# A change to a kernel

A Trainium2 kernel in raw Bass. Each change is traced through the code before it is run; then its result is given, and at the end why.

## The inputs

From the reference program:

~~~python
D_MODEL = 1024
BATCH = 1
SEQ = 512
DEPTH = 1
GRID_W = 64
CTX_LEN = 256
N_MIXERS = 4
EPS = 1e-6
N_MOD = 6
FNET_GROUPS = 4
FNET_GROUP_DIM = D_MODEL // FNET_GROUPS
NA_HEADS = 16
NA_HEAD_DIM = D_MODEL // NA_HEADS
NA_WIN_ROWS = 8
NA_WIN_COLS = 16
SG_CHUNK = 128
SG_GROUPS = 4
SG_DIM = D_MODEL
SG_GROUP_DIM = SG_DIM // SG_GROUPS
ATT_HEADS = 16
ATT_KV_HEADS = 4
ATT_GROUP = ATT_HEADS // ATT_KV_HEADS
ATT_HEAD_DIM = D_MODEL // ATT_HEADS
ATT_Q_BLOCK = 128
ROPE_THETA = 10000.0
FFN_DIM = 2816
FFN_CONV = 3
MIX_WIDTH = D_MODEL
RWKV_WIDTH = MIX_WIDTH // 2
POOL_WIDTH = MIX_WIDTH - RWKV_WIDTH
HEAD_SIZE = 64
N_HEADS = RWKV_WIDTH // HEAD_SIZE
D_DECAY_LORA = max(32, int(round(1.8 * RWKV_WIDTH ** 0.5 / 32)) * 32)
D_AAA_LORA = max(32, int(round(1.8 * RWKV_WIDTH ** 0.5 / 32)) * 32)
D_GATE_LORA = max(32, int(round(0.6 * RWKV_WIDTH ** 0.8 / 32)) * 32)
POOL_WINDOWS = (2, 4, 8, 16)
N_POOL_GROUPS = len(POOL_WINDOWS)
RWKV_COLS = sum(SPLIT_SIZES[:6])
def setup_inputs(seed=0):
    out = dict(first_inputs(seed))
    for name, value in second_inputs(seed + 1).items():
        if name != "x":
            out[name + "_2"] = value
    return out
def setup_inputs(seed=0):
    import zlib
    import numpy as np
    out = dict(_drawn_inputs(seed))
    spreads = {}
    factors = {'b_mod': 4.217,
     'g_norm_mix': 8.0,
     'g_norm_ffn': 7.515,
     'b_ffn_conv': 38.191,
     'w_lora_up_2': 7.835,
     'a0_2': 4.908,
     'ln_b_2': 8.0,
     'k_k_2': 3.08}
    for name, (base, spread) in spreads.items():
        noise = np.random.default_rng([zlib.crc32(name.encode()), seed]).standard_normal(out[name].shape)
        drawn = base * np.exp(spread * noise) if base else spread * noise
        out[name] = jnp.asarray(drawn.astype(out[name].dtype))
    for name, factor in factors.items():
        out[name] = (out[name] * factor).astype(out[name].dtype)
    return out
~~~

## The kernel

This version passes the check below. Parts that the changes do not touch are left out, as marked.

~~~python
from contextlib import ExitStack
import numpy as np
import concourse.bass as bass
from concourse import mybir
P = 128
T = 512
D = 1024
KT = D // P
F = 2816
FT = F // P
TT_ = T // P
FG = 256
# ... lines 13 to 17 left out
HS = 64
PAIRS = RW // P
CH = 64
NCH = T // CH
# ... lines 22 to 26 left out
WINDOWS = (2, 4, 8, 16)
PADW = 16
LEVELS = ()
SB = 32
NSYS = 2 * NCP
# ... lines 32 to 34 left out
IN_STARTS = [IN_FIRST[name] + P * p for name, p in IN_ORDER]
# ... lines 36 to 44 left out
U_IN = U_DN1 + FT
U_OUT = U_IN + len(IN_STARTS)
U_UP2 = U_OUT + KT
# ... lines 48 to 52 left out
HALF = T // 2
# ... lines 54 to 85 left out
def turn_of(which):
    return STATS.index(which) + 1
def wm_places():
    last, turns, res = {}, {}, []
    for i in range(6 * KT):
        if i < 2 * KT:
            n = i % 7
        elif i < 5 * KT:
            n = MID_SLOTS[(i - 2 * KT) % len(MID_SLOTS)]
        else:
            n = 15 + i % 4
        flag = n if n < 15 else n - 12
        turns[flag] = turns.get(flag, 0) + 1
        res.append((n, flag, turns[flag], last.get(n)))
        last[n] = i
    return res
class Buffers:
    def __init__(self, bank, AA, MBR, MK, G1, BT, KT, VT, GH, MT, TT, X, S, RP):
        self.bank, self.AA, self.MBR, self.MK, self.G1, self.BT, self.KT, self.VT = bank, AA, MBR, MK, G1, BT, KT, VT
        self.GH, self.MT, self.TT, self.X, self.S, self.RP = GH, MT, TT, X, S, RP
        self.W = AA[:, :, :].rearrange("q (c h g) k -> q c h (g k)", c=NCP, h=2)
PE_STEPS = (["tV", "tA", "K", "LR", "AV", "G1", "tB", "tK", "W", "GH", "MT", "N", "S1", "RO"]
            + [f"S{c}" for c in range(2, NCH - 1)] + ["Y", "var", "bc"])
VE_STEPS = ["KA", "KR", "LR", "AVb", "G1b", "tK", "Wb", "GHb", "MT", "RP", "y", "inv", "yn"]
AC_STEPS = (["tV", "tA", "AVa", "G1a", "tB", "Wa", "GHa", "S0", "S1", "bias"] + [f"S{c}" for c in range(2, NCH - 1)]
            + ["sq", "sd", "wide"])
PO_STEPS = ["X", "X next", "sum", "out"]
CLEARS = ("TT0", "X0", "TT1", "X1", "MT0", "MT1")
Y_ORDER = [(0, 7), (1, 2), (0, 1), (1, 4), (0, 3), (1, 6), (0, 5), (0, 2), (1, 1), (0, 4), (1, 3), (0, 6), (1, 5), (1, 7)]
def crossed(c, half):
    return half ^ (c & 1)
def place_of(c, half):
    return 2 * crossed(c, half) + c // 2
def cleared_through(name):
    return CLEARS.index(name) + 1
def systems_of(tile, pair):
    half = tile[:, pair // 2 * 2 * NSYS:(pair // 2 + 1) * 2 * NSYS, :].rearrange("q (h p c) t -> q p h c t", h=2, p=2)
    return half[:, pair % 2, :, :, :]
def at(steps, pair, name):
    return pair // 2 * len(steps) + steps.index(name) + 1
def pool_at(pair, name):
    return pair // 2 + 1 if name == "X" else pair // 2 * 2 + PO_STEPS.index(name) + 1
BEFORE_MIX = 3
LOW_FIRST = 5
SOLVED = 29
def in_stages(front, back, closing, order, last_order):
    for s in range(PAIRS + 1):
        turn = {"f": front(s) if s < PAIRS else closing()}
        if s:
            turn["b"] = back(s - 1)
        for who in order if s < PAIRS else last_order:
            if who in turn:
                next(turn[who], None)
        for who in ("b", "f"):
            for _ in turn.get(who, ()):
                pass
def build(nc, a_vec, a_const, a_mask, a_x, a_xt, a_cs, a_wmod, a_w, a_lora, a_pool, out):
# ... lines 143 to 146 left out
    with ExitStack() as ctx:
# ... lines 148 to 187 left out
        def mod(which, m):
            return mods[:, which * KT + m:which * KT + m + 1]
# ... lines 190 to 231 left out
        rB, rK = tiles("rB", 8, 4), tiles("rK", 12, 4)
        rV, rBonus, rG = tiles("rV", 16, 4), tiles("rBonus", 20, 4), tiles("rG", 24, 4)
        pooled = tiles("pooled", 28, 4)
        pk = [tiles(f"pk{p}", n)[:, 0, :] for p, n in enumerate((32, 33, 30, 31))]
        sq = [t[:, 0, :] for t in (tiles("sq0", 34), tiles("sq1", 35), tiles("sq2", 18), tiles("sq3", 19))]
# ... lines 237 to 258 left out
        def half_set(n, **places):
            def w(name, shape):
                return view(f"{name}{n}", shape, places[name])
            return Buffers(
                bank=4 * n, AA=w("AA", [P, 4 * NCP, HS]), MBR=w("MBR", [P, 2, NCP, CH]), MK=w("MK", [P, 2, 2, NCP, CH]),
                G1=w("G1", [P, NCP, 2, P]), BT=w("BT", [P, T]), KT=w("KT", [P, T]), VT=w("VT", [P, T]), GH=w("GH", [P, 2, NSYS, HS]),
                MT=w("MT", [P, NCH, P]), TT=w("TT", [P, NSYS, CH]), X=w("X", [P, NSYS, CH]), S=w("S", [P, NCH, HS]), RP=w("RP", [P, T]))
        sets = [half_set(0, AA=o_act, MBR=o_act + 2 * t4, MK=o_act + 3 * t4, G1=o_act + 5 * t4, BT=o_act + 7 * t4, KT=o_act + 8 * t4, VT=o_act + 9 * t4,
                         GH=o_act + 10 * t4, MT=o_act + 12 * t4, RP=o_act + 14 * t4, TT=o_hid + 36 * t4, X=o_hid + 38 * t4, S=o_hid + 40 * t4),
                half_set(1, AA=o_whi + 6 * t4, G1=o_whi + 2 * t4, MBR=o_whi, VT=o_whi + t4, MT=o_whi + 4 * t4, MK=o_wlo, GH=o_wlo + 2 * t4,
                         RP=o_wlo + 4 * t4, BT=o_wlo + 6 * t4, KT=o_wlo + 7 * t4, TT=o_hid + 37 * t4, X=o_hid + 39 * t4, S=o_hid + 41 * t4)]
        masks = sumsq[:, 0:2 * CH].rearrange("p (k t) -> p k t", t=CH)
# ... lines 271 to 275 left out
        ps = ctx.enter_context(nc.psum_tensor("ps", [P, 8, T], f32))
# ... lines 277 to 297 left out
        def step_waits(eng, p):
            def on(sems_, steps):
                return lambda name: eng.wait_ge(sems_[p % 2], at(steps, p, name))
            return on(tensor_step, PE_STEPS), on(vector_step, VE_STEPS), on(scalar_step, AC_STEPS), lambda name: eng.wait_ge(pool_step[p % 2], pool_at(p, name))
# ... lines 302 to 307 left out
        def _(sp):
# ... lines 309 to 374 left out
            for o in range(2):
                q = slice(o * CH, (o + 1) * CH)
                sp.dma_start(masks[q], a_mask[q, P:P + NMASK].rearrange("p (k t) -> p k t", t=P)[:, :, q]).then_inc(sem("loaded_masks"), 16)
            load_through(U_IN + 6, NU)
            for h in range(2):
                for m in range(KT):
                    sp.wait_ge(sem("y_out"), h * KT + m + 1)
                    sp.dma_start(out[m * P:(m + 1) * P, h * HALF:(h + 1) * HALF], act_out[:, m, h * HALF:(h + 1) * HALF]).then_inc(sem("stored"), 16)
            sp.wait_ge(sem("stored"), 16 * 2 * KT)
        @block.gpsimd
        def _(pool):
# ... lines 386 to 436 left out
            u_next = U_OUT
            def pooling(g, win):
# ... lines 439 to 451 left out
                inv = inv_count[:, g * PADW:(g + 1) * PADW]
                step(nc.gpsimd.tensor_tensor(src[:, PADW:2 * PADW], src[:, PADW:2 * PADW], inv, MUL))
                step(nc.gpsimd.tensor_tensor(src[:, 2 * PADW:], src[:, 2 * PADW:], inv[:, PADW - 1:PADW].to_broadcast([P, T - PADW]), MUL))
# ... lines 455 to 469 left out
            for p in range(PAIRS):
                pool.wait_ge(sem("removed"), p + 1)
                nc.gpsimd.tensor_tensor(rK[:, p, :], rBonus[:, p, :], rK[:, p, :], MUL).then_inc(sem("key_in"), 1)
            low_through(U_IN + 12, U_OUT)
# ... lines 474 to 480 left out
            pool.wait_ge(unit_used, U_OUT)
            cleared(sets[0].MT)
            cleared(sets[1].MT)
            n_step = [0, 0]
            def did(p, name, ins):
                n_step[p % 2] += 1
                assert pool_at(p, name) == n_step[p % 2]
                ins.then_inc(pool_step[p % 2], 1)
                pool.wait_ge(pool_step[p % 2], pool_at(p, name))
            def second_factor(p):
                b = sets[p % 2]
                if p >= 2:
                    pool.wait_ge(tensor_step[p % 2], at(PE_STEPS, p - 2, "W"))
                pool.wait_ge(sem("tri_read"), p // 2 + 1)
                pool.wait_ge(sem("cleared"), len(CLEARS))
                for e in (0, 2):
                    r = slice(e * SB, (e + 1) * SB)
                    ins = nc.gpsimd.tensor_copy(b.X[r, :, SB:CH].rearrange("q (h c) t -> q h c t", h=2), systems_of(off, p)[r])
# ... lines 499 to 501 left out
            def gated(p):
                pool.wait_ge(scalar_step[p % 2], at(AC_STEPS, p, "bias"))
                pool.wait_ge(vector_step[p % 2], at(VE_STEPS, p, "yn"))
                did(p, "sum", nc.gpsimd.tensor_tensor(rB[:, p, :], rB[:, p, :], rBonus[:, p, :], ADD))
                did(p, "out", nc.gpsimd.tensor_tensor(rG[:, p, :], rB[:, p, :], rG[:, p, :], MUL))
            def out_low(name):
                nonlocal u_next
                pool.wait_ge(tensor_step[1], at(PE_STEPS, PAIRS - 1, name))
                low(u_next, u_next % RING)
                u_next += 1
            second_factor(0)
            second_factor(1)
            pool.wait_ge(sem("tri_done"), 1)
            pool.wait_ge(sem("in_read"), len(IN_ORDER))
            for b_ in (pool_b, pool_c):
                n_chain[0] += 1
                nc.gpsimd.memset(b_[:, 0:PADW], 0.0).then_inc(sem("pool_chain"), 1)
                pool.wait_ge(sem("pool_chain"), n_chain[0])
            for g in range(len(WINDOWS)):
                pooling(g, WINDOWS[g])
            second_factor(2)
            second_factor(3)
            gated(0)
            gated(1)
# ... lines 526 to 533 stand in the diff
            for h in range(2):
                x = slice(h * HALF, (h + 1) * HALF)
                for m in range(1, KT - h):
                    pool.wait_ge(f2["nx_sq"], h * KT + m + 1)
                    if m > 1:
                        pool.wait_ge(f2["nx_sum"], h * (KT - 1) + m - 1)
                    nc.gpsimd.tensor_tensor(sumsq[:, x], sq_buf[:, 0, x] if m == 1 else sumsq[:, x], sq_buf[:, m, x], ADD).then_inc(f2["nx_sum"], 1)
        @block.scalar
        def _(act):
            def after(s, n):
                act.wait_ge(s, n)
            def high(u, slot, turn, first=False):
                act.wait_ge(raw_full[slot], 16 * (turn + 1))
                if not first:
                    act.wait_ge(unit_used, u - RING + 1)
                nc.scalar.activation(w_hi[:, slot, :], raw[:, slot, :], ACT.Copy).then_inc(hi_done, 1)
            def high_n(u):
                if u < NU:
                    high(u, u % RING, u // RING, u < RING)
            n_chain = [0]
# ... lines 554 to 560 left out
            for t in range(TT_):
                after(sem(f"loaded_x{t}"), 16)
                chain(nc.scalar.activation(junk[:, :], x_tok[:, t, :], ACT.Square, accum_out=x_ss[:, t:t + 1]))
# ... lines 564 to 568 left out
            high_n(0)
# ... lines 570 to 592 left out
            high_n(1)
# ... lines 594 to 607 left out
            high_n(2)
            for t in range(4, KT):
                f_high(t)
            high_n(3)
            def squares(s_new, s_sq, m, dst, ready=None):
# ... lines 613 to 615 left out
                nc.scalar.activation(dst, xT[:, m, :], ACT.Square).then_inc(s_sq, 1)
            def x0_square(m):
                squares(sem("x0_new"), sem("x0_sq"), m, sumsq[:, :] if m == 0 else sq_buf[:, m, :])
            for m in range(KT):
                high_n(U_FNET + m + AHEAD)
# ... lines 621 to 624 left out
            def root(which):
                after(sem("stat"), turn_of(which))
                nc.scalar.activation(rstd[:, :], ps[:, 6, :], ACT.Sqrt, bias=v("eps"), scale=1.0 / D).then_inc(sem("sd"), 1)
            high_n(U_UP0 + AHEAD)
# ... lines 629 to 635 left out
            def ffn(stage, u_up, u_dn):
# ... lines 637 to 656 left out
                for kt in range(FT - LAST_KT + RING - AHEAD):
                    high_n(u_dn + kt + AHEAD)
# ... lines 659 to 662 left out
            def next_input(s, m, g):
                if m == KT - 1:
                    high_n(U_IN + 1)
                after(s["x_new"], m + 1)
                nc.scalar.activation(act_hi[:, m, :], xT[:, m, :], ACT.Copy, scale=v(g, m)).then_inc(s["nx_hi"], 1)
                nc.scalar.activation(sq_buf[:, m, :], xT[:, m, :], ACT.Square).then_inc(s["nx_sq"], 1)
                if m == KT - 1:
                    high_n(U_IN + AHEAD - 1)
# ... lines 671 to 674 left out
            for m in range(KT):
                if m == KT - 1:
                    high_n(U_UP1 + 1)
                after(s0["x_new"], m + 1)
                nc.scalar.activation(act_hi[:, m, :], xT[:, m, :], ACT.Copy, scale=g_both[:, m:m + 1]).then_inc(s0["nx_hi"], 1)
                nc.scalar.activation(sq_buf[:, m, :], xT[:, m, :], ACT.Square).then_inc(s0["nx_sq"], 1)
                if m == KT - 1:
                    high_n(U_UP1 + AHEAD - 1)
            after(sem("stat"), turn_of("f0"))
            nc.scalar.activation(sumsq[:, :], ps[:, 6, :], ACT.Sqrt, bias=v("eps"), scale=1.0 / D).then_inc(sem("sd"), 1)
            after(sem("mid_ms"), 1)
            nc.scalar.activation(rstd[:, :], rstd[:, :], ACT.Sqrt).then_inc(sem("sd"), 1)
# ... lines 687 to 701 left out
            def decay_gates(p):
# ... lines 703 to 705 left out
                nc.scalar.activation(rB[:, p, :], ps[:, b + 1, :], ACT.Sigmoid, bias=v("a0", p)).then_inc(sem("za_read"), 1)
            def key_gain(p):
                after(sem("za_read"), p + 1)
                nc.scalar.activation(rBonus[:, p, :], rB[:, p, :], ACT.Identity, bias=one_minus_ka[:, p:p + 1], scale=v("k_a", p)).then_inc(sem("key_gain"), 1)
            def exponentials(p):
                after(sem("cs_ready"), p + 1)
                chain(nc.scalar.activation(pchunk[:, p, :], rR[:, p, CH - 1:T:CH], ACT.Exp, scale=-KAPPA))
                nc.scalar.activation(rK[:, p, :], rR[:, p, :], ACT.Exp, scale=KAPPA)
                nc.scalar.activation(rA[:, p, :], rA[:, p, :], ACT.Exp, scale=-KAPPA).then_inc(sem("exps"), 1)
                nc.scalar.activation(rR[:, p, :], rR[:, p, :], ACT.Exp, scale=-KAPPA).then_inc(sem("exps"), 1)
            def key_square(p):
                in_new("k", p)
                nc.scalar.activation(sq[p], pk[p], ACT.Square, scale=v("k_k", p)).then_inc(sem("sq_ready"), 1)
# ... lines 719 to 721 left out
            def widen(p):
                after(sem("nr_inv"), 1)
                nc.scalar.activation(sq[p].rearrange("q (s k) -> q s k", k=HS), norms[:, p, :].unsqueeze(2).to_broadcast([P, NSYS, HS]), ACT.Copy).then_inc(sem("nr_wide"), 1)
# ... lines 725 to 727 left out
            def tri_out(pp):
                after(sem("tri_mm"), 2 * pp + 2)
                src = ps[:, 4 + 2 * pp:6 + 2 * pp, :].rearrange("q h (n t) -> q h n t", t=CH)
# ... lines 731 to 738 left out
                for e in range(2):
                    r = slice(e * CH, e * CH + SB)
                    for x in range(2):
                        q = slice(crossed(x, e) * CH, crossed(x, e) * CH + SB)
                        ins = nc.scalar.activation(off[r, dst, :].rearrange("q (h n x) t -> q h n x t", h=2, x=2)[:, :, :, x, :],
                                                   src[q, :, :, SB:CH].rearrange("q h (n x) t -> q h n x t", x=2)[:, :, :, x, :], ACT.Copy)
                ins.then_inc(sem("tri_read"), 1)
            for i in range(len(IN_STARTS)):
                if U_IN + i + AHEAD < U_OUT:
                    high_n(U_IN + i + AHEAD)
# ... lines 749 to 769 left out
                    own_share(name, p, {"wa": wa[:, 0, :], "gx": gx[:, 0, :], "k": pk[p], "r": rt[:, p % 2, :], "v": rV[:, p, :]}[name])
                if i == 0:
                    in_new("wa")
                    nc.scalar.activation(wa[0:32, 0, :], wa[0:32, 0, :], ACT.Tanh).then_inc(sem("wa_ready"), 1)
                if i == 1:
                    in_new("gx")
                    nc.scalar.activation(gx[:, 0, :], gx[:, 0, :], ACT.Sigmoid).then_inc(sem("g_in"), 1)
                if i == 3:
                    key_square(0)
                if i == 4:
                    key_gain(0)
                    gate_out(0)
                    gate_out(1)
                    key_square(1)
                    key_gain(1)
                if i == 5:
                    key_gain(2)
                    key_gain(3)
                    key_square(2)
                    key_square(3)
# ... lines 790 to 802 stand in the diff
                b = sets[p % 2]
                def did(name, ins):
                    n_step[p % 2] += 1
                    assert at(AC_STEPS, p, name) == n_step[p % 2], name
                    ins.then_inc(scalar_step[p % 2], 1)
                def copy(name, dst, bank, *pattern, **sizes):
                    pe_did(name)
                    src = ps[:, b.bank + bank, :]
                    did(name, nc.scalar.activation(dst, src.rearrange(*pattern, **sizes) if pattern else src, ACT.Copy))
                return pe_did, ve_did, b, did, copy
            def front(p):
                pe_did, ve_did, b, did, copy = pair(p)
# ... lines 815 to 826 stand in the diff
                yield
                copy("tB", b.BT[:, :], 2)
                yield
                pe_did("W")
                did("Wa", nc.scalar.activation(b.W[:, 0:2, :, :], ps[:, b.bank + 2, :].rearrange("q (c h t) -> q c h t", c=2, h=2), ACT.Copy))
                yield
                pe_did("GH")
                did("GHa", nc.scalar.activation(b.GH[:, :, 0:4, :], ps[:, b.bank, :].rearrange("q (s g k) -> q g s k", s=4, g=2), ACT.Copy))
            def back(p):
                pe_did, ve_did, b, did, copy = pair(p)
                def state(c):
                    pe_did("N" if c == 0 else f"S{c}")
                    o = c // 2 * HS
                    did(f"S{c}", nc.scalar.activation(b.S[:, c, :], ps[:, b.bank + 2 + c % 2, o:o + HS], ACT.Copy, scale=pchunk[:, p, c:c + 1]))
                state(0)
                yield
                state(1)
                act.wait_ge(sem("prep"), p + 1)
                did("bias", nc.scalar.activation(rBonus[:, p, :], rBonus[:, p, :], ACT.Identity, bias=v("ln_b", p)))
                yield
# ... lines 847 to 854 stand in the diff
                yield
                ve_did("inv")
                did("wide", nc.scalar.activation(rK[:, p, :].rearrange("q (s k) -> q s k", k=HS), norms[:, p, :].unsqueeze(2).to_broadcast([P, NSYS, HS]), ACT.Copy))
            def mix_hi(p):
                nc.scalar.activation(act_hi[:, p, :], rG[:, p, :], ACT.Copy).then_inc(sem("mix_hi"), 1)
            def pool_hi(g):
                after(sem("pool_mm"), g + 1)
                nc.scalar.activation(act_hi[:, PAIRS + g, :], ps[:, g, :], ACT.Copy, scale=v("pool_scale", g)).then_inc(sem("pool_hi"), 1)
            def closing():
                assert U_OUT % RING == 3
# ... lines 865 to 870 stand in the diff
                act.wait_ge(pool_step[1], pool_at(PAIRS - 3, "out"))
                mix_hi(1)
# ... lines 873 to 892 stand in the diff
                squares(sem("x2_new"), sem("x2_sq"), m, sumsq[:, :] if m == 0 else sq_buf[:, m, :])
            def x2_high(m):
                after(sem("act_free"), m + 1)
                after(sem("x2_new"), m + 1)
                nc.scalar.activation(act_hi[:, m, :], xT[:, m, :], ACT.Copy, scale=v("g_ffn2", m)).then_inc(sem("x2_hi"), 1)
            for m in range(KT - 1):
                if m:
                    high_n(U_OUT + m + AHEAD)
                x2_square(m)
            for m in range(KT):
                if m == 2:
                    high_n(U_OUT + KT - 1 + AHEAD)
                x2_high(m)
            x2_square(KT - 1)
            root("x2")
            ffn(2, U_UP2, U_DN2)
            s2 = ffn_sems(2)
            def y_root(h):
                after(sem("y_stat"), h + 2)
# ... lines 912 to 917 left out
            for h in range(2):
                x = slice(h * HALF, (h + 1) * HALF)
                for m in range(KT):
                    after(s2["x_new"], h * KT + m + 1)
                    nc.scalar.activation(sq_buf[:, m, x], xT[:, m, x], ACT.Square).then_inc(s2["nx_sq"], 1)
# ... lines 923 to 928 left out
        def _(ve):
# ... lines 930 to 1048 left out
            def inverse(which, name=None):
                after(sem("sd"), turn_of(which))
# ... lines 1051 to 1062 left out
            def ffn(stage, u_up):
# ... lines 1064 to 1100 left out
                if stage == 1:
                    ve.wait_ge(sem("sd"), turn_of("f0"))
# ... lines 1103 to 1108 left out
            def next_x(stage, scale, g):
# ... lines 1110 to 1134 left out
                if stage == 0:
# ... lines 1136 to 1140 left out
                    after(sem("sd"), turn_of("f0"))
# ... lines 1142 to 1144 left out
                    after(sem("sd"), turn_of("mid"))
# ... lines 1146 to 1156 left out
            chain(nc.vector.memset(scan_mask[:, 0, 0:T:CH], 0.0))
# ... lines 1158 to 1178 left out
            def raw_removal(p):
                after(sem("key_gain"), p + 1)
                after(sem("exps"), 2 * p + 2)
                stt(rB[:, p, :], pk[p], v("k_k", p), rB[:, p, :], MUL, MUL)
                tt(rB[:, p, :], rB[:, p, :], rK[:, p, :], MUL)
                stt(rA[:, p, :], pk[p], v("k_k", p), rA[:, p, :], MUL, MUL)
            def removal(p):
                after(sem("bc_mm"), p + 1)
                stt(rA[:, p, :], rA[:, p, :], -1.0, ps[:, 4 + p, :], MUL, MUL)
                tt(rB[:, p, :], rB[:, p, :], ps[:, 4 + p, :], MUL, "removed")
# ... lines 1189 to 1202 left out
            def tri_right():
                after(sem("tri_mm"), PAIRS)
                src = ps[:, 6:8, :].rearrange("q h (n t) -> q h n t", t=CH)
# ... lines 1206 to 1226 left out
            for i, (name, p) in enumerate(IN_ORDER):
# ... lines 1228 to 1272 left out
            after(unit_used, U_OUT)
            after(sem("loaded_masks"), 32)
            n_step = [0, 0]
            def pair(p):
                pe_did, ve_did, ac_did, po_did = step_waits(ve, p)
                b = sets[p % 2]
                def did(name, ins):
                    n_step[p % 2] += 1
                    assert at(VE_STEPS, p, name) == n_step[p % 2], name
                    ins.then_inc(vector_step[p % 2], 1)
                def bank(k):
                    return ps[:, b.bank + k, :]
                def by_half(k, first):
                    return ps[:, b.bank + k:b.bank + k + 2, first:first + HALF].rearrange("q o (c t) -> q o c t", t=CH)
                return pe_did, ac_did, b, did, bank, by_half
            def front(p):
                pe_did, ac_did, b, did, bank, by_half = pair(p)
                for name, g in (("KA", 0), ("KR", 1)):
                    pe_did("K")
# ... lines 1292 to 1295 left out
                pe_did("LR")
                did("LR", nc.vector.tensor_tensor(b.MBR[:, :, :, :], by_half(0, 0), over_chunks(masks[:, 1, :], NCP), MUL))
                yield
                pe_did("AV")
                did("AVb", nc.vector.tensor_copy(b.AA[:, 3 * NCP:4 * NCP, :], ps[:, b.bank + 3, 0:HALF].rearrange("q (s k) -> q s k", k=HS)))
# ... lines 1301 to 1309 left out
                pe_did("G1")
                did("G1b", nc.vector.tensor_copy(b.G1[:, 2:4, :, :], bank(1).rearrange("q (c h t) -> q c h t", c=2, h=2)))
                yield
                pe_did("tK")
                did("tK", nc.vector.tensor_copy(b.KT[:, :], bank(3)))
# ... lines 1315 to 1317 left out
                yield
                pe_did("W")
                did("Wb", nc.vector.tensor_copy(b.W[:, 2:4, :, :], bank(3).rearrange("q (c h t) -> q c h t", c=2, h=2)))
                yield
                pe_did("GH")
                did("GHb", nc.vector.tensor_copy(b.GH[:, :, 4:8, :], bank(1).rearrange("q (s g k) -> q g s k", s=4, g=2)))
            def back(p):
                pe_did, ac_did, b, did, bank, by_half = pair(p)
                heads = [(slice(h * HS, (h + 1) * HS)) for h in range(2)]
                pe_did("MT")
                after(sem("cleared"), cleared_through(f"MT{p % 2}"))
                for r in heads:
                    ins = nc.vector.tensor_tensor(b.MT[r, :, r].rearrange("q (c o) t -> q o c t", o=2), by_half(0, 0)[r], over_chunks(ident[r, r], NCP), ADD)
                    if r is heads[0]:
                        ins.then_inc(sem("half_made"), 1)
                did("MT", ins)
                yield
                pe_did("RO")
                did("RP", nc.vector.tensor_tensor(b.RP[:, :].rearrange("q (c o t) -> q o c t", o=2, t=CH), by_half(0, 0),
                                                  rR[:, p, :].rearrange("q (c o t) -> q o c t", o=2, t=CH), ADD))
                yield
                y = rB[:, p, :]
                pe_did("Y")
                did("y", nc.vector.tensor_copy(y.rearrange("q (c o t) -> q o c t", o=2, t=CH), by_half(0, HALF)))
                yield
                ac_did("sd")
                did("inv", nc.vector.reciprocal(norms[:, p, :], norms[:, p, :]))
                yield
                pe_did("bc")
                did("yn", nc.vector.scalar_tensor_tensor(y, y, v("ln_w", p), bank(3), MUL, MUL))
            def mix_lo(p):
                after(sem("mix_hi"), p + 1)
                tt(act_lo[:, p, :], rG[:, p, :], act_hi[:, p, :].bitcast(f32), SUB, "mix_lo")
            def pool_lo(g):
# ... lines 1352 to 1366 stand in the diff
            def x2_new(m):
                after(unit_used, U_OUT + m + 1)
                tt(xT[:, m, :], ps[:, m % 4, :], xT[:, m, :], ADD, "x2_new")
            def x2_sum(m):
                after(sem("x2_sq"), m + 1)
                tt(sumsq[:, :], sumsq[:, :], sq_buf[:, m, :], ADD, "x2_sum")
            def x2_low(m):
                after(sem("x2_hi"), m + 1)
                stt(act_lo[:, m, :], xT[:, m, :], v("g_ffn2", m), act_hi[:, m, :].bitcast(f32), MUL, SUB, "x2_lo")
            for m in range(KT - 1):
                x2_new(m)
                if m:
                    x2_sum(m)
            for m in range(KT):
                x2_low(m)
                if m == LOW_FIRST - 1:
                    x2_new(KT - 1)
            x2_sum(KT - 1)
            inverse("x2")
            ffn(2, U_UP2)
            s2 = ffn_sems(2)
            def x_out(h, m):
                x = slice(h * HALF, (h + 1) * HALF)
# ... lines 1390 to 1394 left out
            def y_tile(h, m):
                x = slice(h * HALF, (h + 1) * HALF)
                after(sem("y_bc"), h + 2)
                after(s2["x_new"], h * KT + m + 1)
                nc.vector.scalar_tensor_tensor(act_out[:, m, x], xT[:, m, x], v("g_last", m), ps[:, 1 + h, 0:HALF], MUL, MUL).then_inc(sem("y_out"), 1)
# ... lines 1400 to 1416 left out
        def _(pe):
# ... lines 1418 to 1599 left out
            def part(u, kt, m, h, stop):
                x = slice(kt * T + h * HALF, kt * T + (h + 1) * HALF)
                return three(ps[:, m, h * HALF:(h + 1) * HALF], *blk(u % RING, m), hid_hi[:, x], hid_lo[:, x], False, stop, skip_group_check=h == 1)
            def last_tiles(s, u_dn):
# ... lines 1604 to 1614 left out
                for m in range(KT):
# ... lines 1616 to 1619 left out
                    if m == Y_ROOT - 1:
                        after(s["nx_sum"], KT - 1)
                        after(s["x_new"], KT + 1)
                        y_stat([sumsq[:, 0:HALF]])
# ... lines 1624 to 1628 left out
                y_stat([sumsq[:, HALF:T], sq_buf[:, KT - 1, HALF:T]])
                after(s["x_new"], KT + 3)
                y_spread(1)
            def y_stat(parts):
                for t in range(2):
                    for i, sums in enumerate(parts):
# ... lines 1635 to 1665 left out
            def key_sums(pp):
                after(sem("za_read"), PAIRS - 1)
                for p in (2 * pp, 2 * pp + 1):
                    after(sem("sq_ready"), p + 1)
                    for t in range(TT_):
                        last = nc.tensor.matmul(ps[:, 4, p * NSYS + 2 * t:p * NSYS + 2 * t + 2], sq[p][:, t * P:(t + 1) * P], bones[:, 0:P:HS], start=True, stop=True)
                last.then_inc(sem("ss_mm"), 1)
            def key_scale(p):
# ... lines 1674 to 1676 left out
                for t in range(TT_):
                    last = nc.tensor.transpose(ps[:, 4 + p, t * P:(t + 1) * P], sq[p][:, t * P:(t + 1) * P], ident)
                last.then_inc(sem("bc_mm"), 1)
            def triangle_grams(p):
                b = 4 + 2 * (p // 2)
                after(sem("removed"), 2 * (p // 2) + 2)
                for c in range(NCP):
                    for odd in range(2):
                        for h in range(2):
                            r, cols = slice(h * HS, (h + 1) * HS), slice(c * P + odd * CH, c * P + (odd + 1) * CH)
                            o = (p % 2 * NCP + c) * CH
                            first = crossed(c, odd) * CH
                            last = nc.tensor.matmul(ps[first:first + CH, b + h, o:o + CH], rB[r, p, cols], rA[r, p, cols], start=True, stop=True)
# ... lines 1690 to 1731 left out
            def pair(p):
                _, ve_did, ac_did, po_did = step_waits(pe, p)
                b = sets[p % 2]
                def did(name, ins):
                    n_step[p % 2] += 1
                    assert at(PE_STEPS, p, name) == n_step[p % 2], name
                    ins.then_inc(tensor_step[p % 2], 1)
                def bank(k):
                    return ps[:, b.bank + k, :]
                def solved(g, c, o, h):
                    return b.GH[halves[o], g, 2 * place_of(c, o) + h, :]
                def tok(tile, c, q, h):
                    return tile[q, c * P + h * HS:c * P + (h + 1) * HS]
                return ve_did, ac_did, po_did, b, did, bank, solved, tok
            halves = [slice(o * CH, (o + 1) * CH) for o in range(2)]
            heads = [slice(h * HS, (h + 1) * HS) for h in range(2)]
            CHUNKS = [(c, o, slice(c * P + o * CH, c * P + (o + 1) * CH)) for c in range(NCP) for o in range(2)]
            def front(p):
                ve_did, ac_did, po_did, b, did, bank, solved, tok = pair(p)
                def token_major(name, src, k):
                    for c in range(NCP):
                        cols = slice(c * P, (c + 1) * P)
                        last = nc.tensor.transpose(bank(k)[:, cols], src[:, p, cols], ident)
# ... lines 1755 to 1760 stand in the diff
                for c in range(NCP):
                    cols = slice(c * P, (c + 1) * P)
                    last = nc.tensor.matmul(bank(0)[:, cols], rV[:, p, cols], cent, start=True, stop=True)
                did("tV", last)
                for c in range(NCP):
                    cols = slice(c * P, (c + 1) * P)
                    if c % 2 == 0:
                        last = nc.tensor.transpose(bank(1)[:, cols], rA[:, p, cols], ident)
                    else:
                        for o in range(2):
                            first = c * P + o * CH
                            last = nc.tensor.matmul(bank(1)[halves[crossed(c, o)], cols], rA[:, p, first:first + CH], ident, start=True, stop=True)
                did("tA", last)
                yield
                if p >= 2:
                    pe.wait_ge(scalar_step[p % 2], at(AC_STEPS, p - 2, "sd"))
                    pe.wait_ge(vector_step[p % 2], at(VE_STEPS, p - 2, "yn"))
                elif p == 1:
                    after(sem("prep"), 4)
                after(sem("key_in"), p + 1)
                for c, o, cols in CHUNKS:
                    for h, r in enumerate(heads):
                        last = nc.tensor.matmul(bank(2 + h)[halves[o], c * P:(c + 1) * P], rK[r, p, cols], rAR[r, :, p, cols], start=True, stop=True)
                did("K", last)
                yield
                ac_did("tV")
                ac_did("tA")
                for c, o, cols in CHUNKS:
                    for h, r in enumerate(heads):
                        last = nc.tensor.matmul(bank(h)[halves[o], c * CH:(c + 1) * CH], rB[r, p, cols], rR[r, p, cols], start=True, stop=True)
                did("LR", last)
# ... lines 1792 to 1807 left out
                ve_did("KA")
                ve_did("KR")
                did("AV", chunk_products(2, HS, lambda row, c, h: b.MK[halves[row], 0, h, c, :], lambda row, c, h: b.VT[halves[row], c * P + h * HS:c * P + (h + 1) * HS], True))
                yield
                ve_did("LR")
                if p == 0:
                    keep_busy(b.bank, 5)
                ac_did("AVa")
                ve_did("AVb")
# ... lines 1817 to 1820 left out
                token_major("tB", rB, 2)
                yield
                token_major("tK", rK, 3)
                yield
                po_did("X")
                ac_did("G1a")
                ve_did("G1b")
                ac_did("tB")
                ve_did("tK")
                did("W", chunk_products(2, P, lambda row, c, h: b.X[halves[row], h * NCP + c, :], lambda row, c, h: b.G1[halves[row], place_of(c, row), h, :], True))
                yield
                ac_did("Wa")
                ve_did("Wb")
                did("GH", chunk_products(0, P, factor, lambda row, c, h: b.W[halves[row], place_of(c, row), h, :], False))
            def back(p):
                ve_did, ac_did, po_did, b, did, bank, solved, tok = pair(p)
                ac_did("GHa")
                ve_did("GHb")
                for c in range(NCP):
                    for o, q in enumerate(halves):
                        for h, r in enumerate(heads):
                            last = nc.tensor.matmul(ps[r, b.bank + o, c * CH:(c + 1) * CH], solved(0, c, o, h), tok(b.BT, c, q, h), start=True, stop=True)
                did("MT", last)
                for c in range(NCP):
                    for lhs, rhs, first in ((lambda o, h: tok(b.BT, c, halves[o], h), lambda o, h: solved(1, c, o, h), True), (lambda o, h: tok(b.KT, c, halves[o], h), lambda o, h: tok(b.VT, c, halves[o], h), False)):
                        for o, q in enumerate(halves):
                            for h, r in enumerate(heads):
# ... lines 1848 to 1850 left out
                def state(c):
                    o = c // 2 * HS
                    did(f"S{c}", nc.tensor.matmul(bank(2 + c % 2)[:, o:o + HS], b.MT[:, c, :], b.S[:, c - 1, :], start=False, stop=True, skip_group_check=True))
                ac_did("S0")
                ve_did("MT")
                state(1)
                for c in range(NCP):
                    for o, q in enumerate(halves):
                        for h, r in enumerate(heads):
                            last = nc.tensor.matmul(ps[r, b.bank + o, c * CH:(c + 1) * CH], solved(0, c, o, h), b.MBR[q, h, c, :], start=True, stop=True)
                for c in range(NCP):
                    for lhs, rhs, first in ((lambda o, h: solved(1, c, o, h), lambda o, h: b.MBR[halves[o], h, c, :], True), (lambda o, h: tok(b.VT, c, halves[o], h), lambda o, h: b.MK[halves[o], 1, h, c, :], False)):
                        for o, q in enumerate(halves):
                            for h, r in enumerate(heads):
                                last = nc.tensor.matmul(ps[r, b.bank + o, HALF + c * CH:HALF + (c + 1) * CH], lhs(o, h), rhs(o, h), start=first and c == 0, stop=not first, skip_group_check=c > 0)
                did("RO", last)
                yield
                for c in range(2, NCH - 1):
                    ac_did(f"S{c - 1}")
                    state(c)
                    yield
                ac_did(f"S{NCH - 2}")
                ve_did("RP")
                for n in range(2 * (NCH - 1)):
                    h, c = Y_ORDER[n]
                    r = heads[h]
                    o = HALF + c // 2 * CH
                    last = nc.tensor.matmul(ps[r, b.bank + c % 2, o:o + CH], b.S[r, c - 1, :], b.RP[r, c * CH:(c + 1) * CH], start=False, stop=True, skip_group_check=True)
                did("Y", last)
                yield
                ac_did("sq")
                for t in range(TT_):
                    last = nc.tensor.matmul(bank(2)[:, 2 * t:2 * t + 2], rK[:, p, t * P:(t + 1) * P], bones[:, 0:P:HS], start=True, stop=True)
                did("var", last)
                yield
                ac_did("wide")
                for t in range(TT_):
                    last = nc.tensor.transpose(bank(3)[:, t * P:(t + 1) * P], rK[:, p, t * P:(t + 1) * P], ident)
                did("bc", last)
            def out_block(m, k, start, stop):
                u = U_OUT + m
                if start:
                    after(lo_done, u + 1)
                    if m < RING:
                        after(sem("pool_lo"), m + 1)
                    else:
                        after(sem("x2_new"), m - 3)
                if m == 0:
                    after(*((sem("mix_lo"), k + 1) if k < PAIRS else (sem("pool_lo"), k - PAIRS + 1)))
                last = three(ps[:, m % 4, :], *blk(u % RING, k), act_hi[:, k, :], act_lo[:, k, :], start, stop)
                if stop and m < KT - 1:
                    last.then_inc(unit_used, 1)
                return last
            others = [k for k in range(KT) if k != PAIRS - 1]
            def closing():
                after(sem("pooled"), len(WINDOWS))
                pe.wait_ge(vector_step[0], at(VE_STEPS, PAIRS - 2, "yn"))
# ... lines 1908 to 1918 stand in the diff
                for k in others:
                    out_block(m, k, k == 0, False)
                out_block(m, PAIRS - 1, False, True)
            for k in range(KT):
                out_block(KT - 1, k, k == 0, k == KT - 1).then_inc(sem("act_free"), 1)
            ffn(2, U_UP2, U_DN2, tile_by_tile(sem("x2_lo")), lambda: stat(sem("x2_sum"), KT - 1), given_back(sem("act_free"), 1))
def _columns(a):
    return np.asarray(a).reshape(-1, P).T
def _by_output(w):
    return w.reshape(KT, P, -1, P).transpose(2, 1, 0, 3).reshape(-1, P, D)
def _tables():
    l = np.arange(T)
    cos_k, sin_k = np.arange(NCOS), np.arange(NSIN)
    cs = np.concatenate([np.cos(2 * np.pi * (np.outer(l, cos_k) % T) / T), np.sin(2 * np.pi * (np.outer(l, sin_k) % T) / T)], 1)
    cs[:, NCOS] = 0.0
    cs = cs.reshape(TT_, P, NF).transpose(1, 0, 2)
    c = np.arange(FG)
    ang = 2 * np.pi * (np.outer(c, c) % FG) / FG
    norm = 1.0 / np.sqrt(T * FG)
    chan = np.stack([np.cos(ang) * norm, np.sin(ang) * norm]).reshape(2, 2, P, 2, P).transpose(2, 0, 1, 3, 4).reshape(P, D)
    i = np.arange(P)
    inv = np.stack([1.0 / np.minimum(np.arange(PADW) + 1, w) for w in WINDOWS]).reshape(1, -1).repeat(P, 0)
    const = np.concatenate([np.eye(P), np.ones((P, P)), (i[:, None] // HS == i // HS) * 1.0, inv], 1)
    s, t = i[:, None], i[None, :]
    same = s // CH == t // CH
# ... lines 1944 to 1988 left out
~~~

## The check

Each version is built for the chip and then run in the instruction-level simulator with its race detector on. The run must end, and the outputs must be finite and agree with the reference within bounds. A version can fail by a data race, a semaphore race, a deadlock, NaN or inf, wrong values, a read of memory that it has not written, or a refusal by the build. The simulator fills memory that was never written with NaN and refuses most reads of bytes that still belong to an earlier tile. The race detector takes semaphore waits and drains, with what follows from them, as order. Queue order serves between TensorE's matmuls and transposes, except in the row-tile case below; on another engine it does not order a compute instruction's write after an earlier compute instruction's read, whatever the distance. It also counts as data races, when nothing orders them, two engines on one PSUM bank and 32-partition quadrant, reads included; two matmuls from different row tiles of one tiling mode into one bank and quadrant; and two Pool instructions in which different Q7 cores both read or both write the same 16 partitions, the cores being counted from each operand's start partition. A wait on an engine's compute instruction covers its earlier compute instructions. Most reads of SBUF or PSUM bytes last written under another tensor's name are refused, padding included.

## Change 1, to the kernel above

~~~diff
--- before.py
+++ after.py
@@ -526,8 +526,8 @@
             gated(2)
             out_low("N")
             out_low("RO")
+            out_low("RO")
             gated(3)
-            out_low("RO")
             out_low("Y")
             low_through(u_next, NU)
             f2 = ffn_sems(2)
@@ -790,13 +790,13 @@
                     exponentials(2)
                     exponentials(3)
             n_step = [0, 0]
-            def triangle_blocks(p):
+            def triangle_blocks(p, which):
                 b = sets[p % 2]
                 act.wait_ge(sem("tri_done"), 1)
                 act.wait_ge(sem("cleared"), cleared_through(f"TT{p % 2}"))
                 if p >= 2:
                     act.wait_ge(tensor_step[p % 2], at(PE_STEPS, p - 2, "GH"))
-                for e in range(2 if p == 0 else 4):
+                for e in which:
                     triangle_block(nc.scalar.copy, p, e)
             def pair(p):
                 pe_did, ve_did, ac_did, po_did = step_waits(act, p)
@@ -815,12 +815,15 @@
                 copy("tV", b.VT[:, :], 0)
                 copy("tA", b.AA[:, 0:2 * NCP, :], 1, "q (s k) -> q s k", k=HS)
                 if p:
-                    triangle_blocks(p)
+                    triangle_blocks(p, (0, 1))
+                yield
+                if p:
+                    triangle_blocks(p, (2, 3))
                 yield
                 pe_did("AV")
                 did("AVa", nc.scalar.activation(b.AA[:, 2 * NCP:3 * NCP, :], ps[:, b.bank + 2, 0:HALF].rearrange("q (s k) -> q s k", k=HS), ACT.Copy))
                 if p == 0:
-                    triangle_blocks(p)
+                    triangle_blocks(p, (0, 1))
                 yield
                 pe_did("G1")
                 did("G1a", nc.scalar.activation(b.G1[:, 0:2, :, :], ps[:, b.bank, :].rearrange("q (c h t) -> q c h t", c=2, h=2), ACT.Copy))
@@ -847,8 +850,9 @@
                 for c in range(2, NCH - 1):
                     state(c)
                     yield
-                ve_did("y")
-                did("sq", nc.scalar.activation(rK[:, p, :], rB[:, p, :], ACT.Square))
+                pe_did("Y")
+                did("sq", nc.scalar.activation(rK[:, p, :].rearrange("q (c o t) -> q o c t", o=2, t=CH),
+                                               ps[:, b.bank:b.bank + 2, HALF:].rearrange("q o (c t) -> q o c t", t=CH), ACT.Square))
                 yield
                 pe_did("var")
                 did("sd", nc.scalar.activation(norms[:, p, :], ps[:, b.bank + 2, 0:NSYS], ACT.Sqrt, bias=v("gn_eps"), scale=1.0 / HS))
@@ -865,6 +869,11 @@
                 act.wait_ge(tensor_step[1], at(PE_STEPS, PAIRS - 1, "N"))
                 high_n(U_OUT)
                 yield
+                act.wait_ge(tensor_step[1], at(PE_STEPS, PAIRS - 1, "RO"))
+                high_n(U_OUT + 1)
+                yield
+                pool_hi(0)
+                yield
                 act.wait_ge(pool_step[0], pool_at(PAIRS - 2, "out"))
                 mix_hi(0)
                 yield
@@ -873,20 +882,15 @@
                 yield
                 mix_hi(2)
                 yield
-                pool_hi(0)
-                yield
-                act.wait_ge(tensor_step[1], at(PE_STEPS, PAIRS - 1, "RO"))
-                high_n(U_OUT + 1)
+                high_n(U_OUT + 2)
                 yield
                 pool_hi(1)
-                yield
                 pool_hi(2)
                 yield
                 pool_hi(3)
-                high_n(U_OUT + 2)
                 act.wait_ge(tensor_step[1], at(PE_STEPS, PAIRS - 1, "Y"))
                 high_n(U_OUT + RING - 1)
-            in_stages(front, back, closing, "fbbbbfbbfbfbfbbf", "bfbbfbfbfbfbfbfbfbf")
+            in_stages(front, back, closing, "fbfbbbfbbfbfbfbbf", "bfbfbfbfbfbfbfbfbbf")
             act.wait_ge(pool_step[1], pool_at(PAIRS - 1, "out"))
             mix_hi(PAIRS - 1)
             def x2_square(m):
@@ -1352,15 +1356,15 @@
                 after(sem("pool_hi"), g + 1)
                 stt(act_lo[:, PAIRS + g, :], ps[:, g, :], v("pool_scale", g), act_hi[:, PAIRS + g, :].bitcast(f32), MUL, SUB, "pool_lo")
             def closing():
+                pool_lo(0)
                 mix_lo(0)
+                yield
                 mix_lo(1)
-                yield
                 mix_lo(2)
-                pool_lo(0)
                 yield
                 pool_lo(1)
-                yield
                 pool_lo(2)
+                yield
                 pool_lo(3)
             in_stages(front, back, closing, "bfbffffbfbfb", "bbffbfbfb")
             mix_lo(PAIRS - 1)
@@ -1755,6 +1759,7 @@
                     did(name, last)
                 if p >= 2:
                     pe.wait_ge(vector_step[p % 2], at(VE_STEPS, p - 2, "y"))
+                    pe.wait_ge(scalar_step[p % 2], at(AC_STEPS, p - 2, "sq"))
                 elif p == 1:
                     after(sem("prep"), 2)
                 after(sem("centre"), 2)
@@ -1908,11 +1913,10 @@
                 for g in range(len(WINDOWS)):
                     nc.tensor.matmul(ps[:, g, :], w_pool[:, g, :], pooled[:, g, :], start=True, stop=True).then_inc(sem("pool_mm"), 1)
                     yield
-                for n, (m, k) in enumerate((m, k) for m in range(BEFORE_MIX) for k in others):
+                for m, k in ((m, k) for m in range(BEFORE_MIX) for k in others):
                     out_block(m, k, k == 0, False)
-                    if n % 2:
-                        yield
-            in_stages(front, back, closing, "fbfbbfbfbfbfbfbfbfb", "bbfbfbfbfbbbffbffb")
+                    yield
+            in_stages(front, back, closing, "fbfbbfbfbfbfbfbfbfb", "bbfbfbfbfbfbfbffbffffb")
             for m in range(BEFORE_MIX):
                 out_block(m, PAIRS - 1, False, True)
             for m in range(BEFORE_MIX, KT - 1):
~~~

### Trace

1. The diff, hunk by hunk.
 - Pool tail: the second `out_low("RO")` moves ahead of `gated(3)` (ring slot of unit U_OUT+2).
 - `triangle_blocks(p, which)`: the caller now gives the block list.
 - ScalarE `front`: blocks (0,1), a new `yield`, then (2,3) for p > 0; (0,1) for p = 0. Touches `b.TT`.
 - ScalarE `back`: "sq" waits `pe_did("Y")` in place of `ve_did("y")`, and reads `ps[:, b.bank:b.bank + 2, HALF:]` in place of `rB[:, p, :]`. It still writes `rK[:, p, :]`.
 - ScalarE `closing` and order strings: `high_n`, `pool_hi` and `mix_hi` are reordered.
 - VectorE `closing`: `pool_lo(0)` first.
 - TensorE `front`: for p >= 2 an added wait on ScalarE "sq" of p-2.
 - TensorE `closing`: one `yield` per `out_block`, with a new last-stage order string.

2. Pool hunk. Does writing the slot of U_OUT+2 after "RO" overwrite live bytes of set 1? `assert U_OUT % RING == 3`; if RING is 4 (its definition is left out), U_OUT+2 falls in slot 1. A unit is 1024 fp32, that is 2*t4 with t4 one 512-column tile, so slot 1 of `w_lo` is 2*t4 to 4*t4, where `GH=o_wlo + 2*t4` stands. The last printed reader of GH is `solved(...)` before `did("RO", last)`. On the `w_hi` side slot 1 is `G1=o_whi + 2*t4`, last read for "W". Both last reads stand at or before "RO", for which the moved call waits, so the move closes. Unit U_OUT+3 is slot 2 (MT and RP), still behind "Y".

3. Triangle split. Does any TensorE reader of TT outrun blocks (2,3)? For p > 0 the ScalarE order is tV, tA, blocks 0 and 1, blocks 2 and 3, AVa, G1a, tB, Wa. TensorE waits `ac_did("AVa")` before G1 and `ac_did("Wa")` before GH, and a wait on an engine's compute instruction covers its earlier compute instructions. For p = 0 the blocks still follow AVa, as before. The body of `triangle_block` is left out. For p >= 2 the wait on "GH" of p-2 is repeated with each half. This closes.

4. ScalarE order string. `front` now has 7 segments: tV/tA, blocks, AVa, G1a, tB, Wa, GHa. `back` has 10: S0, S1+bias, S2 to S6, sq, sd, wide. "fbfbbbfbbfbfbfbbf" has 7 f and 10 b. The step assertions count per parity, and front(s) and back(s-1) have opposite parities, so neither counter is disturbed.

5. The "sq" hunk. New: `pe_did("Y")`, then ScalarE reads banks b.bank and b.bank+1, columns 256 to 511, all 128 partitions. For p = 0 these are banks 0 and 1; for p = 1, banks 4 and 5. A ScalarE PSUM read is legal. The shapes agree: both sides are [q, 2, 4, 64] over 512 elements, and chunk c = 2*(c//2)+o maps to bank o as in the VectorE copy. The destination `rK[:, p, :]` was last read by TensorE's "tK" transpose, before "Y". Values are unchanged, since y is a plain copy of the same bytes.

6. Who else reads those banks at that time? VectorE `back` has `pe_did("Y")` followed by `did("y", nc.vector.tensor_copy(y..., by_half(0, HALF)))`, with `by_half` over `ps[:, b.bank + k:b.bank + k + 2, first:first + HALF]`. With k = 0 and first = 256 this is the same two banks and all four quadrants. The Trainium skill's PSUM page states that ScalarE and VectorE on one bank and quadrant at once collide, read against read included. Is there an order between "y" and "sq"?

7. Order y before sq: the removed `ve_did("y")` gave it. ScalarE now reaches "sq" in stage p+1 after S6 and after the front's tB, whose wait is on TensorE's "tB". For p = 0 and 1 TensorE names VectorE "y" of this pair in a wait in `front(p+2)`, one stage later, and "Y" itself precedes "y". No printed wait carries "y" to ScalarE before "sq".

8. Order sq before y: VectorE's string "bfbffffbfbfb" puts y after five f segments and before the last two. GHb closes the front, so it comes after y. The first front step tied to a ScalarE step after "sq" is GH, through `ac_did("Wa")`, and VectorE meets it only in GHb. Earlier ones (AV, G1, tK, W) hang on ScalarE steps up to tB, which stands ahead of "sq". `ac_did("sd")` comes in the segment after y. No order exists this way either. Omitted VectorE lines between AVb and G1b belong to steps upstream of W and cannot depend on Wa through the printed chain.

9. First instance: p = 0, stage 1. Tensor step "Y" on `tensor_step[0]` releases both engines. ScalarE squares banks 0 and 1 while VectorE copies banks 0 and 1, unordered. At p = 3 in the last stage VectorE's y follows mix_lo(2), tied to mix_hi(2), which stands before sq on ScalarE, so the pair is unordered there too.

10. The added TensorE wait on "sq" of p-2 faces only the next write of these banks (tV, tA), which TensorE's own `ac_did("sq")` before "var" already orders after the ScalarE read. It does not separate the two readers.

11. Closing stage, for deadlock. In "bbfbfbfbfbfbfbffbffffb" f5 is out_block(0,0), which needs pool_lo(0) and mix_lo(0), both on VectorE after RP, which needs "RO". out_block(0,5) is f9, after the var segment if Y is b7, and needs pool_lo(1), which follows y. out_block(0,7) is f11 and needs pool_lo(3), which follows inv; inv needs sd, which needs var. ScalarE's pool_hi(3) follows wide, which needs inv. No cycle is seen.

12. Weighing. The pool, triangle and closing hunks close on the printed waits. The "sq" hunk leaves ScalarE and VectorE reading the same two banks and all quadrants after a single TensorE step with no order between them, on every pair. The run is expected to be stopped by a PSUM bank conflict, first at p = 0 in stage 1.

Verdict before the run: it fails with a data race (chance of passing: 4 in 100).

### Result

The version failed with a data race.

~~~text
PsumBankConflict: PSUM bank conflict (core 0): Activation READ(ps) and the earlier DVE READ(ps) both use PSUM bank 0, partitions 0-31, and nothing orders them: the earlier instruction is DVE instruction #540 and engine Activation is only synchronized with DVE instructions through #537.
Prior Instruction I-3419 : DVE TensorCopy wait:S[tensor_step0]>=20 out=[dt.float32@rB_84_set:[[2048, 128], [64, 2], [128, 4], [1, 64]]] in=[dt.float32@ps_set+256:[[4096, 128], [512, 2], [1, 256]]]  update:S[vector_step0]++1
Current Instruction I-1818 : ACT Activation wait:S[tensor_step0]>=20 out=[dt.float32@rK_85_set:[[2048, 128], [64, 2], [128, 4], [1, 64]]] in=[dt.float32@ps_set+256:[[4096, 128], [512, 2], [1, 256]], 0, 1, 0] func=ActivationFunctionType.Square  update:S[scalar_step0]++1
~~~

## Trying a fix

Steps 5 to 9 found this. Activation I-1818 is "sq" and DVE I-3419 is "y"; both wait only for `tensor_step0` 20, "Y", and read bank 0. A repair must order these reads; making "y" wait for "sq" keeps the square's early start from PSUM.

~~~diff
--- before.py
+++ after.py
@@ -1343,4 +1343,5 @@
                 y = rB[:, p, :]
                 pe_did("Y")
+                ac_did("sq")
                 did("y", nc.vector.tensor_copy(y.rearrange("q (c o t) -> q o c t", o=2, t=CH), by_half(0, HALF)))
                 yield
~~~

The VectorE copy now starts after the ScalarE square on every pair. The new risk is a cycle: "sq" needs "Y", S6 and the front's tB, or in the last stage `mix_hi(2)` and `high_n(U_OUT + 2)`; no printed wait ties these to "y" or later VectorE work. "yn" still follows "y" through "inv", "wide" and "bc". Left-out lines and a fault hidden behind the first conflict remain the doubt. Chance of passing: 86 in 100.

The patched version passed the check.

The run confirms that ordering "y" after "sq" removes the conflict and that no cycle arises; the patched version was not run on a chip. The patch cures the fault. It gives up any overlap of the two reads but keeps the square on PSUM. Restoring `ve_did("y")` before "sq" would also order them, with the square second; that was not run. TensorE's added wait on "sq" is now implied by its wait on "y".

## Why change 1 failed

The deciding rule comes from the check text and the Trainium skill's page on PSUM: two engines on one bank and quadrant collide, reads included. Before the change the square read SBUF `rB`, and `ve_did("y")` put it after the copy.

By the skill page the fault is real on a chip: the hardware does not arbitrate, an overlap raises `PSUM_COLLISION`, and colliding reads mostly return wrong data. One tensor step releases both reads and nothing orders them, so they may overlap (not run on a chip).

The trace in hindsight. Steps 6 to 8 decided it, and they hold: the same two banks, the lost `ve_did("y")`, and no path either way. Step 9 named the reported instance. Step 2 rested on RING being 4, step 11 on "if Y is b7", and step 8 on unseen VectorE lines. The failing run does not settle the pool, triangle and closing hunks; the patched version passed with them unchanged, which tests them together and none alone. No second fault was named.

To carry over. When a ScalarE step is moved from an SBUF copy to the PSUM banks that VectorE is copying, check that a semaphore orders the two reads; a shared wait on the TensorE producer does not, and read against read collides.
